# A change to a kernel

A Trainium2 kernel in Tile. Each change is traced through the code before it is run; then its result is given, and at the end why.

## The inputs

From the reference program:

~~~python
D_MODEL = 1024
BATCH = 1
SEQ = 1024
DEPTH = 2
N_META = 16
CHUNK = 64
N_PAD = (-N_META) % CHUNK
DN_HEADS = 4
DN_HEAD_DIM = 128
DN_WIDTH = DN_HEADS * DN_HEAD_DIM
SC_GROUPS = 4
SC_WIDTH = D_MODEL - DN_WIDTH
MIX_WIDTH = DN_WIDTH + SC_WIDTH
DN_CONV = 3
SC_CONV = 3
D_FF = ((-(-8 * D_MODEL // 3) + 255) // 256) * 256
RMS_EPS = 1e-6
L2_EPS = 1e-6
IN_SIZES = (3 * DN_WIDTH, DN_WIDTH, 2 * DN_HEADS, 2 * DN_HEADS, SC_WIDTH, SC_WIDTH, SC_WIDTH)
IN_WIDTH = 4 * DN_WIDTH + 4 * DN_HEADS + 3 * SC_WIDTH
kernel_name = "hymba_gdn_shortconv_encoder"
_drawn_inputs = setup_inputs
def setup_inputs(seed: int = 0) -> dict:
    key = jax.random.key(seed)
    ks = jax.random.split(key, 16)
    f32 = jnp.float32
    x = jax.random.normal(ks[0], (BATCH, SEQ, D_MODEL), f32)
    meta_tokens = jax.random.normal(ks[1], (N_META, D_MODEL), f32)
    norm1_w = 1.0 + 0.01 * jax.random.normal(ks[2], (DEPTH, D_MODEL), f32)
    w_in = jax.random.normal(ks[3], (DEPTH, D_MODEL, IN_WIDTH), f32) * D_MODEL ** -0.5
    conv_qkv_w = jax.random.normal(ks[4], (DEPTH, DN_CONV, 3 * DN_WIDTH), f32) * DN_CONV ** -0.5
    a_log = jnp.log(jax.random.uniform(ks[5], (DEPTH, 2, DN_HEADS), f32, minval=1.0, maxval=16.0))
    dt = jnp.exp(jax.random.uniform(ks[6], (DEPTH, 2, DN_HEADS), f32,
                                    minval=math.log(1e-3), maxval=math.log(1e-1)))
    dt_bias = dt + jnp.log(-jnp.expm1(-dt))
    dn_norm_w = 1.0 + 0.01 * jax.random.normal(ks[7], (DEPTH, DN_HEAD_DIM), f32)
    sc_conv_w = jax.random.normal(ks[8], (DEPTH, SC_CONV, SC_WIDTH), f32) * SC_CONV ** -0.5
    w_out = jax.random.normal(ks[9], (DEPTH, MIX_WIDTH, D_MODEL), f32) * MIX_WIDTH ** -0.5
    norm2_w = 1.0 + 0.01 * jax.random.normal(ks[10], (DEPTH, D_MODEL), f32)
    w_gate_up = jax.random.normal(ks[11], (DEPTH, D_MODEL, 2 * D_FF), f32) * D_MODEL ** -0.5
    w_down = jax.random.normal(ks[12], (DEPTH, D_FF, D_MODEL), f32) * D_FF ** -0.5
    final_norm_w = 1.0 + 0.01 * jax.random.normal(ks[13], (D_MODEL,), f32)
    return {"x": x, "meta_tokens": meta_tokens, "norm1_w": norm1_w, "w_in": w_in,
            "conv_qkv_w": conv_qkv_w, "a_log": a_log, "dt_bias": dt_bias,
            "dn_norm_w": dn_norm_w, "sc_conv_w": sc_conv_w, "w_out": w_out,
            "norm2_w": norm2_w, "w_gate_up": w_gate_up, "w_down": w_down,
            "final_norm_w": final_norm_w}
def setup_inputs(seed=0):
    import zlib
    import numpy as np
    out = dict(_drawn_inputs(seed))
    spreads = {}
    factors = {'meta_tokens': 2.865,
     'norm1_w': 3.116,
     'dn_norm_w': 8.0,
     'norm2_w': 6.153,
     'final_norm_w': 5.486}
    for name, (base, spread) in spreads.items():
        noise = np.random.default_rng([zlib.crc32(name.encode()), seed]).standard_normal(out[name].shape)
        drawn = base * np.exp(spread * noise) if base else spread * noise
        out[name] = __import__('jax').numpy.asarray(drawn.astype(out[name].dtype))
    for name, factor in factors.items():
        out[name] = (out[name] * factor).astype(out[name].dtype)
    return out
~~~

## The kernel

This version passes the check below. Parts that the changes do not touch are left out, as marked.

~~~python
from contextlib import ExitStack
import concourse.bass as bass
import concourse.tile as tile
from concourse import mybir
from concourse._compat import with_exitstack
F32 = mybir.dt.float32
F32R = mybir.dt.float32r
BF16 = mybir.dt.bfloat16
AF = mybir.ActivationFunctionType
ALU = mybir.AluOpType
DEPTH = 2
D = 1024
KT = 8
NMETA = 16
L = 1040
# ... lines 16 to 32 left out
def trunk(ctx: ExitStack, tc: tile.TileContext, xT, w_in, w_ba, w_out, w_gu, w_dn,
          par_d, alog_d, dtb_d, cst_d, eye_d, out):
    nc = tc.nc
    sb = ctx.enter_context(tc.tile_pool(name="sb", bufs=1))
# ... lines 37 to 49 left out
    def c4k(tag="c"):
        return sb.tile([128, L], F32, tag="c", bufs=2, name=nm(tag))
# ... lines 52 to 62 left out
    def after(ins, prev):
        if prev is not None:
            tc.add_manual_dep(ins.ins, prev.ins.name, dep, reason="order")
        return ins
# ... lines 67 to 70 left out
    tt = nc.vector.tensor_tensor
# ... lines 72 to 85 left out
    jobs, jobs2, jobs3 = [], [], []
# ... lines 87 to 91 left out
            return f()
        here = tc.cur_priority
        at_prio(cell[0])
        r = f()
        cell[0] = tc.cur_priority
        at_prio(here)
        return r
    def wsplit(src, hi, lo, raw=None):
        kk = src.shape[1]
        if raw is None:
            raw = wp.tile([128, WK, 128], F32, tag="raw", bufs=2, name=nm("raw"))
        dma(raw[:, 0:kk, :], src)
        whi_done[0] = hasten(wpr, lambda: act(out=hi, in_=raw[:, 0:kk, :], func=AF.Copy))
        whi_done[1] = hasten(wpr, lambda: tt(out=lo, in0=raw[:, 0:kk, :], in1=hi.bitcast(F32), op=ALU.subtract))
    def wload(src, nk):
        res = []
        step = min(nk, WK)
        for k0 in range(0, nk, step):
            kk = min(step, nk - k0)
            hi = wp.tile([128, WK, 128], F32R, tag="whi", name=nm("whi"))
            lo = wp.tile([128, WK, 128], F32R, tag="wlo", name=nm("wlo"))
            wsplit(src[:, k0:k0 + kk, :], hi[:, 0:kk, :], lo[:, 0:kk, :])
            for k in range(kk):
# ... lines 115 to 121 stand in the diff
            ps = (pool or pacc)()
            K = len(xs)
            here = tc.cur_priority
            if mmp[0] is not None:
                at_prio(mmp[0])
            ks = order if order and n1 == L else range(K)
            for i, k in enumerate(ks):
                (wh, wl), (xh, xl) = ws[k], xs[k]
                mm(ps[:, :n], wh, xh[:, n0:n1], start=(i == 0), stop=False)
                mm(ps[:, :n], wh, xl[:, n0:n1], start=False, stop=False)
                last_mm[0] = mm(ps[:, :n], wl, xh[:, n0:n1], start=False, stop=(i == K - 1))
            ends_.append(last_mm[0])
            if mmp[0] is not None:
                mmp[0] = tc.cur_priority
                at_prio(here)
# ... lines 137 to 143 stand in the diff
            for q in (jobs, jobs2, jobs3):
                f = q.pop(0) if q else None
                if f is not None:
                    f()
    def split_scaled(h, wcol, xh, xl):
        act(out=xh, in_=h, func=AF.Copy, scale=wcol)
        return stt(out=xl, in0=h, scalar=wcol, in1=xh.bitcast(F32), op0=ALU.mult, op1=ALU.subtract)
    def add_sq(h, ss, first, add=nc.vector.tensor_tensor, dve=False, prev=None):
        if first:
            after(act(out=ss, in_=h, func=AF.Square), prev)
        else:
            sq = c4k("sq")[:, 0:h.shape[1]]
            if dve:
                after(tt(out=sq, in0=h, in1=h, op=ALU.mult), prev)
            else:
                after(act(out=sq, in_=h, func=AF.Square), prev)
            add(out=ss, in0=ss, in1=sq, op=ALU.add)
    cols = {}
    def finish_rstd(ss, chunks):
        for j, (n0, n1) in enumerate(chunks):
            n = n1 - n0
            ps = bank("abb"[j])
            mm(ps[:, :n], ones, ss[:, n0:n1], start=True, stop=True)
            act(out=ss[:, n0:n1], in_=ps[:, :n], func=AF.Sqrt, scale=1.0 / D, bias=cols["eps"])
            nc.vector.reciprocal(out=ss[:, n0:n1], in_=ss[:, n0:n1])
    def finish_bc(ss, n0, n1, dst, ps=None, r=None):
        e = (n1 - n0) // 4
        sums = ps is None
        ps = bank("a") if sums else ps
        for j in range(4 if sums else 0):
            mm(ps[32 * j:32 * j + 32, 0:e], ones[:, 0:32], ss[:, n0 + e * j:n0 + e * j + e], start=True, stop=True, skip_group_check=True)
        r = (c4k("r") if r is None else r)[:, 0:e]
        act(out=r, in_=ps[:, 0:e], func=AF.Sqrt, scale=1.0 / D, bias=cols["eps"])
        nc.vector.reciprocal(out=r, in_=r)
        dma(dst[:, 0:e], r.rearrange("(a b) c -> a b c", b=32)[:, 0, :])
        if 4 * e == L:
            dma(ss[:, n0:n1], dst.rearrange("a e -> (a e)").partition_broadcast(128))
        else:
            dma(ss[:, n0:n1].rearrange("p (a e) -> p a e", a=4), dst[:, 0:e].partition_broadcast(128))
    S = [(("a0", "a1", "a2"), "a3"), (("b0", "b1", "b2"), "b3")]
    def new_x(tags):
        (t0, t1, t2), r = tags
        A, B, C = big(t0, F32R), big(t1, F32R), big(t2, F32R)
        R = [row(r, F32R, 3) for _ in range(3)] + [row(r + "f", F32R)]
        return [(A[:, k, :], B[:, k, :]) for k in range(4)] + [(C[:, k, :], R[k]) for k in range(4)]
    x = new_x(S[0])
    h0 = [big(S[1][0][0]), big(S[1][0][1])]
    ss = row("rstd")
# ... lines 192 to 201 left out
    for j, (n0, n1) in enumerate(FULL):
# ... lines 203 to 217 left out
    sqs = [sqs[:, i, :] for i in range(4)] + [c4k("sq") for _ in range(2)]
# ... lines 219 to 223 left out
        return tt(out=sqs[i], in0=hv[m], in1=hv[m], op=ALU.mult)
    def first_sums():
        order = (0, 4, 1, 5, 2, 6, 3, 7)
        for i0 in (0, 2, 4, 6):
            ready = [square(i, order[i]) for i in (i0, i0 + 1)]
            for i in (i0, i0 + 1):
                for j in range(4):
                    one = mm(fps[32 * j:32 * j + 32, 0:260], ones[:, 0:32], sqs[i][:, 260 * j:260 * j + 260], start=(i == 0), stop=(i == KT - 1), skip_group_check=True)
                    if i == i0 and j == 0:
                        after(one, ready[1])
# ... lines 234 to 243 left out
    nc.vector.memset(sel, 0.0)
    nc.vector.memset(sel[:, 3:4], 1.0)
    tt(out=sel2, in0=ident[:, 0:16], in1=ident[:, 32:48], op=ALU.add)
    for j in (2, 3):
        tt(out=sel2, in0=sel2, in1=ident[:, 32 * j:32 * j + 16], op=ALU.add)
    dma(misc, cst_d[:, C_MISC:C_MISC + 1])
    mask16 = misc[:, 0:1]
    cols["eps"] = epsc
    alog = sb.tile([128, 2, 8], F32, name="alog")
    dtb = sb.tile([128, 2, 8], F32, name="dtb")
    dma(alog, alog_d.partition_broadcast(128))
    dma(dtb, dtb_d.partition_broadcast(128))
    hsrc = xT
    for l in range(DEPTH):
        last = l == DEPTH - 1
        X, Y = S[l % 2], S[1 - l % 2]
        pcol = lambda c: par[:, l * P_L + c:l * P_L + c + 1]
        pcol2 = lambda c, n: par[:, l * P_L + c:l * P_L + c + n]
        rstd = ss
        base = tc.cur_priority
        o0 = 16 if last else 0
        ochunks = TAIL if last else FULL
        def inproj(i, evac, pool=None, chunks=FULL, order=None):
            ws = pre.pop(i) if i in pre else wload(w_in[l, i], KT)
# ... lines 268 to 274 stand in the diff
                nc.vector.tensor_copy(t[:, n0:n1], ps)
            return f
        def trow():
            return row(Y[1], F32, 3)
        def conv(src, dst, wc, prev=None):
            after(act(out=dst, in_=src, func=AF.Copy, scale=pcol(wc + 1)), prev)
            stt(out=dst[:, 1:L], in0=src[:, 0:L - 1], scalar=pcol(wc), in1=dst[:, 1:L], op0=ALU.mult, op1=ALU.add)
            stt(out=dst[:, 0:L - 1], in0=src[:, 1:L], scalar=pcol(wc + 2), in1=dst[:, 0:L - 1], op0=ALU.mult, op1=ALU.add)
        szd = dram.tile([4, 128, L], F32, name=nm("szd"))
        yd = dram.tile([4, 128, L], F32, name=nm("yd"))
        vkd = dram.tile([9, 128, 2, 512], F32, name=nm("vkd"))
        aqd = dram.tile([9, 2, 128, 512], F32, name=nm("aqd"))
        gd = dram.tile([72, 128], F32, name=nm("gd"))
        rnd = dram.tile([8, L], F32, name=nm("rnd"))
        od = dram.tile([9, 128, 512], F32, name=nm("od"))
        hd = dram.tile([KT, 128, L], F32, name=nm("hd"))
        m0d = dram.tile([2, 2, 4, 16, 16], F32, name=nm("m0d"))
        rsd = [dram.tile([4, 260], F32, name=nm("rsd")) for _ in range(2)]
        off = sb.tile([128, 2, 128], F32, tag="off", name=nm("off"))
        dma(off.rearrange("p a b -> p (a b)"), cst_d[:, C_NF:C_NF + 256])
        gt = big("P0")
        wr = gt[:, 3, 0:128].rearrange("p (k m) -> p k m", k=8)
        wb = gt[:, 3, 128:384].rearrange("p (k m) -> p k m", k=8)
        bat = gt[:, 0, :]
# ... lines 299 to 310 left out
        def gates():
            tt(out=bat, in0=bat, in1=rstd, op=ALU.mult)
# ... lines 313 to 367 left out
        kq = {"q": big(Y[0][1]), "k": big(Y[0][0])}
        QT, KTt = kq["q"], kq["k"]
        def normalise(dst, l2, r):
# ... lines 371 to 375 left out
            for h in range(H):
                bc = c4k("bc")
                qdma(bc, rnd[r + h].partition_broadcast(128))
                tt(out=dst[:, h, :], in0=dst[:, h, :], in1=bc, op=ALU.mult)
        def k_out(c, prev):
# ... lines 381 to 383 left out
            for h in range(H):
                after(nc.tensor.transpose(ps[:, h * 128:(h + 1) * 128], KTt[:, h, s0:s0 + 128], ident), prev if h == 0 else None)
# ... lines 386 to 405 left out
        Pd, Pv = [], []
# ... lines 407 to 410 left out
        def chunk_g(c):
            if not Pd:
                Pd.extend(sb.tile([128, 4 * L], F32, tag=f"P{d}", name=nm("P")) for d in range(2))
                Pv.extend(p[:, 0:4096].rearrange("p (q i) -> p q i", i=128) for p in Pd)
                p_ = sb.tile([128, 4 * L], F32, tag=Y[0][2], name=nm("ptm"))
                ptm.extend(p_[:, 512 * i:512 * i + 512].rearrange("p (h i) -> p h i", h=4) for i in range(8))
            n, s0 = span(c)
            for d in (dirs0 if c == 0 else (0, 1)):
                gr = ptm[(2 * c + d) % 8]
                adma(gr[0:n, :, 0:n], gd[36 * d + 4 * c:36 * d + 4 * c + 4, 0:n].partition_broadcast(n))
                for h in range(H):
                    stt(out=gr[0:n, h, 0:n], in0=gr[0:n, h, 0:n], scalar=nGb[0:n, d, c, h:h + 1], in1=off[0:n, d, 0:n], op0=ALU.subtract, op1=ALU.add)
                act(out=gr[0:n, :, 0:n], in_=gr[0:n, :, 0:n], func=AF.Exp, scale=-1.0)
                if c > 0 or not last:
                    adma(dtd[c, d].rearrange("p (h i) -> p h i", h=4)[0:n, :, 0:n], gr[0:n, :, 0:n])
        def chunk_p(c):
            n, s0 = span(c)
            kk = bank("b").rearrange("p (h i) -> p h i", h=4)
            for h in range(H):
                end = mm(kk[:, h, 0:n], KTt[:, h, s0:s0 + 128], KTt[:, h, s0:s0 + n], start=True, stop=True)
                if h == 0:
                    after(end, last_mm[0])
            k_out(c, end)
            for d in (dirs0 if c == 0 else (0, 1)):
                gr = ptm[(2 * c + d) % 8]
                P0 = t2k("p0")[0:16, :, 0:16] if c == 0 else None
                dst = P0 if c == 0 else Pv[d][:, 4 * c - 4:4 * c, :]
                tt(out=dst, in0=kk[0:n, :, 0:n], in1=gr[0:n, :, 0:n], op=ALU.mult)
                if c == 0:
                    dma(m0d[d, 0].rearrange("h j i -> j h i"), P0)
                    def meta(d=d):
                        mt = t2k("mt").rearrange("p a b -> p (a b)")[0:4].rearrange("p (w a b) -> p w a b", w=2, a=16)
                        Wm, Zm = mt[:, 0], mt[:, 1]
                        Tm = t2k("mt").rearrange("p a b -> p (a b)")[0:4, 0:256].rearrange("p (a b) -> p a b", a=16)
                        dma(Wm, m0d[d, 0])
                        dma(Zm, eye_d[0:4, :, :][:, 0:16, 0:16])
                        for s in (range(15, 0, -1) if d == 0 else range(0, 15)):
                            r0, r1, a0, a1 = (0, s, s, 16) if d == 0 else (s + 1, 16, 0, s + 1)
                            sh = [4, r1 - r0, a1 - a0]
                            ptt(out=Tm[:, r0:r1, a0:a1], in0=Wm[:, r0:r1, s:s + 1].to_broadcast(sh), in1=Zm[:, s:s + 1, a0:a1].to_broadcast(sh), op=ALU.mult)
                            ptt(out=Zm[:, r0:r1, a0:a1], in0=Zm[:, r0:r1, a0:a1], in1=Tm[:, r0:r1, a0:a1], op=ALU.subtract)
                        dma(m0d[d, 1], Zm)
                        pack(Z0[d][:, 0:16], m0d[d, 1])
                    metas.append(meta)
            if c in (0, 5) and metas:
                metas.pop(0)()
        def chunk_a0():
            qk = bank("b")
            low(lambda: [mm(qk[32 * h:32 * h + 32, 0:16], KTt[:, h, 0:32], QT[:, h, 0:16], start=True, stop=True, skip_group_check=True) for h in range(H)])
            for d in range(2):
                dt_ = t2k("dt")[:, 0, 0:16]
                nc.vector.memset(dt_, 0.0)
                pack(dt_, dtd[0, d].rearrange("p (h i) -> h p i", h=4)[:, 0:16, 0:16])
                tt(out=at0[d][:, 0:16], in0=qk[:, 0:16], in1=dt_, op=ALU.mult)
        def chunk_a(c):
            if c == 0:
                return None if last else chunk_a0()
            n, s0 = span(c)
            qk = bank("b").rearrange("p (h i) -> p h i", h=4)
            low(lambda: [mm(qk[0:n, h, 0:n], KTt[:, h, s0:s0 + n], QT[:, h, s0:s0 + n], start=True, stop=True) for h in range(H)])
            for d in (0, 1):
                dt_ = t2k("dt")
                adma(dt_[0:n, :, 0:n], dtd[c, d].rearrange("p (h i) -> p h i", h=4)[0:n, :, 0:n])
                tt(out=dt_, in0=qk[0:n, :, 0:n], in1=dt_[0:n, :, 0:n], op=ALU.mult)
                dma(aqd[c, d], dt_.rearrange("p a b -> p (a b)"))
        B = [slice(32 * b, 32 * b + 32) for b in range(4)]
        inv = {}
        def sub_start():
            tile_ = big(Y[0][2]).rearrange("p a b -> p (a b)")
            inv["W"], inv["X"] = tile_[:, 0:2048], tile_[:, 2048:4096]
            W, Xi = (inv[n].rearrange("p (d a b) -> p d a b", d=2, a=32) for n in "WX")
            dg = [c4k("x")[:, 0:1024].rearrange("p (a b) -> p a b", a=32) for _ in range(2)]
# ... lines 483 to 489 stand in the diff
            Tm = c4k("Tm")
            for j in range(0, 31):
                sh = [128, 2, 31 - j, j + 1]
                t = Tm[:, 0:2 * sh[2] * sh[3]].rearrange("p (d a b) -> p d a b", d=2, a=sh[2])
                tt(out=t, in0=W[:, :, j + 1:32, j:j + 1].to_broadcast(sh), in1=Xi[:, :, j:j + 1, 0:j + 1].to_broadcast(sh), op=ALU.mult)
                tt(out=Xi[:, :, j + 1:32, 0:j + 1], in0=Xi[:, :, j + 1:32, 0:j + 1], in1=t, op=ALU.subtract)
        def invert():
# ... lines 497 to 505 stand in the diff
            pairs = [(0, 0, 1), (0, 2, 3), (1, 3, 2), (1, 1, 0)]
# ... lines 507 to 517 stand in the diff
            def view(t, c):
                return t.rearrange("p (q c) -> p q c", c=c)
            banks_ = {}
            def first(part):
                if part == 0:
                    banks_["1"] = [view(bank("f"), 32) for _ in halves]
                pss = banks_["1"]
                def turn(q):
                    out = []
                    for i in range(2):
                        out += [mm(pss[i][B[s ^ 2 * i], q, :], Pv[d][B[f], 16 * i + q, B[s]], XB[d][B[f], 16 * i + q, :], **kw) for (d, f, s) in pairs]
                    return out
                low(lambda: [turn(q) for q in range(8 * part, 8 * part + 8)][0][0], True)
                if part == 1:
                    act(out=QS[:, halves[0], :], in_=pss[0], func=AF.Copy, scale=-1.0)
                    act(out=QS[H64[0], halves[1], :], in_=pss[1][H64[1]], func=AF.Copy, scale=-1.0)
                    act(out=QS[H64[1], halves[1], :], in_=pss[1][H64[0]], func=AF.Copy, scale=-1.0)
            def second_third(qs, part):
                if part == 0:
                    banks_["2"] = [view(bank(t), 32) for t in "bf"]
                ps2, ps3 = banks_["2"]
                def turn(q):
                    out = [mm(ps2[B[f], q - qs.start, :], QS[B[s], q, :], Pv[d][B[s], q, B[s]], **kw) for (d, f, s) in pairs]
                    return out + [mm(ps3[B[s], q - qs.start, :], Pv[d][B[s], q, B[s]], QS[B[s], q, :], **kw) for (d, f, s) in (pairs[0], pairs[2])]
                low(lambda: [turn(q) for q in range(qs.start + 8 * part, qs.start + 8 * part + 8)][0][0], True)
                if part == 0:
                    return
                for d, f, s in (pairs[0], pairs[2]):
                    fo = 32 * (f % 2)
                    nc.vector.tensor_copy(XF[B[s], qs, fo:fo + 32], ps3[B[s]])
                for i, (d, f, s) in enumerate(pairs):
                    if i % 2:
                        act(out=Pv[d][B[f], qs, B[s]], in_=ps2[B[f]], func=AF.Copy)
                    else:
                        nc.vector.tensor_copy(Pv[d][B[f], qs, B[s]], ps2[B[f]])
            eights = [slice(8 * i, 8 * i + 8) for i in range(4)]
            def fourth():
                pss = [view(bank("fb"[i % 2]), 64) for i in range(4)]
                def turns(i):
                    out = []
                    for q in range(8):
                        for j in (i, i + 1):
                            for d in range(2):
                                F_, S_ = H64[d], H64[1 - d]
                                out.append(mm(pss[j][S_ if j == i else F_, q, :], Pv[d][F_, 8 * j + q, S_], XF[F_, 8 * j + q, :], **kw))
                    return out
                low(lambda: [turns(i) for i in (0, 2)][0][0], True)
                for j in range(4):
                    if j % 2 == 0:
                        act(out=XS[:, eights[j], :], in_=pss[j], func=AF.Copy, scale=-1.0)
                    else:
                        act(out=XS[H64[0], eights[j], :], in_=pss[j][H64[1]], func=AF.Copy, scale=-1.0)
                        ts(out=XS[H64[1], eights[j], :], in0=pss[j][H64[0]], scalar1=-1.0, scalar2=None, op0=ALU.mult)
            def fifth():
                pss = [view(bank("fb"[i % 2]), 64) for i in range(4)]
                def turns(i):
                    out = []
                    for q in range(8):
                        for j in (i, i + 1):
                            for d in range(2):
                                F_, S_ = H64[d], H64[1 - d]
                                out.append(mm(pss[j][F_ if j == i else S_, q, :], XS[S_, 8 * j + q, :], Pv[d][S_, 8 * j + q, S_], **kw))
                    return out
                low(lambda: [turns(i) for i in (0, 2)][0][0], True)
                for j in range(4):
                    for d in range(2):
                        F_, S_ = H64[d], H64[1 - d]
                        to, ps = Pv[d][F_, eights[j], S_], pss[j][F_ if j % 2 == 0 else S_]
                        if d == 0:
# ... lines 587 to 593 stand in the diff
            if which not in l2s:
                l2s[which] = bank("f")
            for j, (n0, n1) in enumerate([(260 * j, 260 * j + 260) for j in range(4)]):
                one = mm(l2s[which][32 * j:32 * j + 32, :n1 - n0], sel[:, 3 - q:35 - q], sq_[:, n0:n1], start=(q == 0), stop=(q == 3), skip_group_check=True)
                if j == 0:
                    after(one, last_mm[0])
            if q == 3 and which == "k":
                normalise(KTt, l2s["k"], 4)
            elif q == 3:
                query_lengths(l2s["q"])
        def query_lengths(l2):
            r4 = t2k("r4").rearrange("p a b -> p (a b)")[:, 0:260]
            nc.vector.tensor_copy(r4, l2[:, 0:260])
            for h in range(H):
                qdma(rnd[h].rearrange("(a c) -> a c", a=4), r4.rearrange("(a b) c -> a b c", b=32)[:, h, :])
            rows = t2k("rows").rearrange("p a b -> p (a b)")[:, 0:128]
            nc.gpsimd.memset(rows, 0.0)
            for h in range(H):
                qdma(rows[9 * h:9 * h + 1, 0:16], rnd[h:h + 1, 0:16])
                qdma(rows[9 * h + 1:9 * h + 9, :], rnd[h, 16:L].rearrange("(c p) -> c p", p=128))
            def turn():
                ps = pa()
                low(lambda: nc.tensor.transpose(ps[:, 0:128], rows, ident))
                ts(out=g[:, 0].rearrange("p c h -> p h c"), in0=ps[:, 0:36].rearrange("p (h c) -> p h c", h=4), scalar1=HD * EPS, scalar2=HD * EPS * EPS, op0=ALU.mult, op1=ALU.add)
                if not last:
                    m0_col(2, g[:, 0, 0, :])
            jobs.append(turn)
        def lengths(which, q, row_, buf):
            act(out=row_, in_=row_, func=AF.Silu)
            act(out=buf, in_=row_, func=AF.Square)
            jobs.append(lambda: sums(which, q, buf))
# ... lines 625 to 629 left out
        if l == 0:
            opened = [trow(), trow()]
            ws = [pre.pop(4), pre.pop(5)]
            for n0n1 in FULL:
                for t, w, pool in zip(opened, ws, (None, lambda: bank("f"))):
                    dense(w, x, [n0n1], to_row_late(t), pool)
                    if n0n1[1] == L and pool is None:
                        first_sums()
                        gate_rows()
        for pos, i in enumerate(seq):
            hh = pos % 4
            if pos == 2:
                evp[0] = base - 60000
            lov[0] = pos > 3
            late = pos < (2, 1)[l]
            if pos < len(opened):
                t = opened[pos]
            else:
                t = trow()
                inproj(i, to_row_late(t) if late else to_row(t))
            if late:
                tt(out=t, in0=t, in1=rstd, op=ALU.mult)
            dst = (QT if i < 4 else KTt)[:, hh, :]
# ... lines 653 to 673 stand in the diff
        def z_tile(m):
            t = trow()
            inproj(12 + m, to_row(t), chunks=ochunks)
            t = t[:, o0:L]
            act(out=t, in_=t, func=AF.Silu)
            ts(out=t, in0=t, scalar1=pcol(P_DN), scalar2=None, op0=ALU.mult)
            dma(szd[m][:, o0:L], t)
        def low(f, hold=False):
            here = tc.cur_priority
            at_prio(mmp[0])
            one = f()
            if hold:
                after(one, last_mm[0])
            mmp[0] = tc.cur_priority
            at_prio(here)
        def v_store(i, v, c0):
            ps = pa()
            if c0 == 0:
                low(lambda: nc.tensor.transpose(ps[:, 0:128], v[:, 0:128], ident))
                vm = t2k("vm")[0:32, 0, :]
                here = tc.cur_priority
                at_prio(evp[0])
                nc.vector.tensor_copy(vm, ps[0:32, 0:128])
                evp[0] = tc.cur_priority
                at_prio(here)
                dma(vkd[0, 0:32, 0, i * 128:(i + 1) * 128], vm)
            else:
                vt = v[:, 16 + 128 * (c0 - 1):16 + 128 * (c0 + 3)]
                for c in range(4):
                    low(lambda: nc.tensor.transpose(ps[:, c * 128:(c + 1) * 128], vt[:, 128 * c:128 * c + 128], ident))
                act(out=vt, in_=ps, func=AF.Copy)
                adma(vkd[c0:c0 + 4, :, 0, i * 128:(i + 1) * 128].rearrange("c p e -> p c e"), vt.rearrange("p (c e) -> p c e", c=4))
        ca = [0, 1, 8, 2, 7, 3, 6, 4, 5]
        for i in range(4):
            t = trow()
            inproj(8 + i, to_row(t))
            v = trow() if i % 2 == 0 else row(Y[1] + "f")
            conv(t, v, P_CV + 3 * (8 + i))
            act(out=v, in_=v, func=AF.Silu)
            jobs.extend([lambda i=i, v=v, c0=c0: v_store(i, v, c0) for c0 in (0, 1, 5)])
        def sc_tile(i):
            t0 = trow()
            inproj(16 + 3 * i, to_row(t0))
# ... lines 717 to 723 stand in the diff
            conv(t0, t2, P_SC + 3 * i)
            if i < 3:
                t1 = trow()
                inproj(18 + 3 * i, to_row(t1), chunks=ochunks)
                tt(out=t2[:, o0:L], in0=t2[:, o0:L], in1=t1[:, o0:L], op=ALU.mult)
                dma(yd[i][:, o0:L], t2[:, o0:L])
            else:
                tt(out=t2, in0=t2, in1=rstd, op=ALU.mult)
                inproj(18 + 3 * i, times(t2), chunks=ochunks, order=(4, 5, 6, 7, 0, 1, 2, 3))
            return t2
        y3 = None
        for j, q in enumerate((4, 5, 0, 6, 7, 1, 2, 3)):
            lov[0] = j < 2
# ... lines 737 to 743 stand in the diff
                z_tile(q - 4)
        mmp[0] = None
        evp[0] = None
        assert not (jobs or jobs2 or jobs3)
        top = tc.cur_priority
        rec = sb.tile([128, 4 * L], F32, tag=Y[0][2], name=nm("rec"))
        O = QT
        St = [t2k("S") for _ in range(2)]
        qso = [t2k("qs") for _ in range(2)]
        vvs = [c4k("vv") for _ in range(2)]
        bk = [[bank("f"), bank("f")], [bank("b"), bank("b")]]
        fin = row(Y[1] + "f")
        nfin = [0]
        done = set()
        read = {}
        def v4(t, p=128):
            return t[0:p].rearrange("p (h e) -> p h e", h=4)
        ready, ends = [{}, {}], [None, None]
        def scan_step(d, c, first, final, tied=False, behind=None):
            n, s0 = 128, 16 + 128 * (c - 1)
            base = d * 2048
            V, K, A, sz = (rec[:, base + 512 * i:base + 512 * i + 512].rearrange("p (h e) -> p h e", h=4) for i in range(4))
            dma(V[0:n].rearrange("p h e -> p (h e)"), vkd[c, 0:n, 0, :])
# ... lines 767 to 769 left out
            Zs = [Pv[d][:, (c - 1) * 4 + h, :] for h in range(4)]
# ... lines 771 to 775 left out
            def gm(*args, **kw):
                one = mm(*args, **kw)
                if opened[0] is not None and tied:
                    after(one, ready[1 - d].get(opened[0]) if tied == 1 else ends[1 - d])
                if opened[0] == "A":
                    after(one, behind)
# ... lines 782 to 786 left out
            if first:
                r = V
            else:
# ... lines 790 to 794 left out
                for h in range(H):
                    ready[d]["B"] = stt(out=r[0:n, h, :], in0=ks[0:n, h, :], scalar=negE[0:n, d, c, h:h + 1], in1=V[0:n, h, :], op0=ALU.mult, op1=ALU.add)
            qs = None
            if not first:
                qs = qso[d]
                for h in range(H):
                    gm(b1[0:n, h, :], QT[:, h, s0:s0 + n], St[d][:, h, :], start=True, stop=True)
                for h in range(H):
                    act(out=qs[0:n, h, :], in_=b1[0:n, h, :], func=AF.Copy, scale=negE[0:n, d, c, h:h + 1])
            yield
            vr = b1
            group("B")
# ... lines 807 to 821 left out
            if not final:
                for h in range(H):
                    if first:
# ... lines 825 to 828 left out
            if c not in done:
                done.add(c)
                if first:
                    act(out=vs.rearrange("p h e -> p (h e)"), in_=pof, func=AF.Copy)
                else:
                    tt(out=vs, in0=po, in1=qs, op=ALU.subtract)
                dma(od[c], vs.rearrange("p h e -> p (h e)"))
            else:
                finalize(c, n, s0, pof, qs, sz)
        def meta_step(d, tied=False, behind=None):
# ... lines 839 to 843 left out
            vn, qs = vv[:, 0:128], qso[d].rearrange("p h e -> p (h e)")[:, 0:128]
            P = [slice(32 * h, 32 * h + 32) for h in range(H)]
            J = [slice(32 * h, 32 * h + 16) for h in range(H)]
            def heads(ps, lhs, rhs, ph=None, start=True, stop=True):
                for h in range(H):
                    one = mm(ps[P[h], 0:128], lhs(h), rhs(h), start=start, stop=stop, skip_group_check=True)
                    if h == 0 and ph and tied:
                        after(one, ready[1 - d].get(ph) if tied == 1 else ends[1 - d])
                    if h == 0 and ph == "A":
                        after(one, behind)
                ends[d] = one
            if d == 0:
                dma(K, vkd[0, 0:32, 1, :].rearrange("t (h e) -> h t e", h=4))
                yield
                heads(b1, lambda h: Z0[0][J[h], :], lambda h: V[J[h], :], "B")
# ... lines 859 to 866 left out
                if tied:
                    after(one, ready[1].get("C") if tied == 1 else ends[1])
# ... lines 869 to 872 left out
            ready[d]["B"] = stt(out=vn, in0=b0[:, 0:128], scalar=m0[:, 1:2], in1=V, op0=ALU.mult, op1=ALU.add)
            heads(b1, lambda h: QT[:, h, 0:32], lambda h: St[d][:, h, :])
            act(out=qs, in_=b1[:, 0:128], func=AF.Copy, scale=m0[:, 1:2])
            yield
            heads(b1, lambda h: Z0[1][J[h], :], lambda h: vn[J[h], :], "B")
# ... lines 878 to 885 left out
            tt(out=o, in0=b1[:, 0:128], in1=qs, op=ALU.subtract)
# ... lines 887 to 895 left out
        def finalize(c, n, s0, pof, qs, sz):
# ... lines 897 to 901 left out
            tt(out=o, in0=o, in1=qs[0:n], op=ALU.subtract)
# ... lines 903 to 916 left out
        for group in order:
            steps = []
            for i, (d, s) in enumerate(group):
                c, tied, behind = s if d == 0 else 8 - s, len(group) > 1 and 1 + i, ends_[-3] if s == 8 else None
                steps.append(meta_step(d, tied, behind) if c == 0 else scan_step(d, c, s == 0, s == (8, nb - 1)[d], tied, behind))
# ... lines 922 to 940 left out
        for i in range(4):
# ... lines 942 to 944 left out
            yt.append(t)
            ys.append((yh[:, i, :], row(X[1], F32R, 3) if i < 3 else row(X[1] + "f", F32R)))
        for j, (n0, n1) in enumerate(chunks):
            for t, (hi, lo) in zip(yt, ys):
                after(act(out=hi[:, n0:n1], in_=t[:, n0:n1], func=AF.Copy), read.get((1, 2)) if j and not last else None)
                tt(out=lo[:, n0:n1], in0=t[:, n0:n1], in1=hi[:, n0:n1].bitcast(F32), op=ALU.subtract)
        def add_h(m, then=None):
            def f(ps, n0, n1):
                tt(out=hr[m][:, n0:n1], in0=ps, in1=hr[m][:, n0:n1], op=ALU.add)
                if then is not None:
                    then(n0, n1)
            return f
        def next_norm(m, xm, wcol, ss):
            def f(n0, n1):
                split_scaled(hr[m][:, n0:n1], wcol, xm[0][:, n0:n1], xm[1][:, n0:n1])
                add_sq(hr[m][:, n0:n1], ss[:, n0:n1], m == 0)
# ... lines 961 to 967 left out
        NB = 2 * E
        cut = [o0 + E * i for i in range(5)]
        hcut = [[(cut[1], cut[2]), (cut[2], cut[3])], [(cut[0], cut[1]), (cut[3], cut[4])]]
        for (n0, n1) in hcut[0] + hcut[1]:
# ... lines 972 to 981 left out
        ss = row("rstd")
        def out_part(z, m):
# ... lines 984 to 987 left out
            else:
                sq = c4k("sq")[:, 0:NB].rearrange("p (g e) -> p g e", g=2)
                act(out=sq, in_=v, func=AF.Square)
                tt(out=sv, in0=sv, in1=sq, op=ALU.add)
# ... lines 992 to 1033 left out
        def prod(ps, w, t, j, first, stop=True, prev=None):
            nk = w[0].shape[1]
            for k in range(nk):
                cs = slice(CW * j, CW * j + CW)
                th, tl = (t[0][k], t[1][k]) if isinstance(t[0], list) else (t[0][:, k, :], t[1][:, k, :])
                one = mm(ps[:, :CW], w[0][:, k, :], th[:, cs], start=first and k == 0, stop=False, skip_group_check=True)
                if prev is not None and k == 0:
                    after(one, prev)
# ... lines 1042 to 1061 left out
        def early_weights(i):
            f, q = EARLY[i]
            A = raw4("raw")
            dma(A, w_gu[l, f, 0, :, 4 * q:4 * q + 4, :])
            ew[f, q] = w_op(A, True)
        def early_part(f, q):
            w = ew.pop((f, q))
            if q == 0:
                early[f] = (row(Y[1], F32, 3), row(X[1], F32, 3)) if f < 3 else (row((X, Y)[f % 2][1] + "f"), c4k())
# ... lines 1071 to 1135 left out
        def behind(ins):
            return after(ins, read_out.get(at[0] - 2))
# ... lines 1138 to 1147 left out
        def s_raw(n):
            r = n // 2
            if ("S", r) not in dw:
                dw["S", r] = row(Y[1], F32, 3) if r < 3 else c4k("S") if r < 5 else row(X[1] + "f")
# ... lines 1152 to 1164 left out
        def s_under(f):
            adds = []
            for i, n in enumerate({18: range(0, 4), 19: range(4, 8), 20: (8, 9), 21: (10, 11)}.get(f, ())):
# ... lines 1168 to 1180 left out
                adds.append((S, S, o))
# ... lines 1182 to 1201 left out
        def t_raw(i):
            return dw["B"][:, 7 * NB:8 * NB] if i == 8 else dw["Tr"][:, NB * i:NB * i + NB]
        def b_room(n=1):
# ... lines 1205 to 1211 left out
            return dw["B"][:, c0:c0 + n * NB]
# ... lines 1213 to 1244 left out
        for n in range(12):
            under[n + (15 if last else 3)].append(lambda n=n: s_sum("S2", n))
            under[n + 49].append(lambda n=n: s_sum("S3", n))
        for t in range(4, NP * 7):
            u = max(0, 4 * (t // 3 - 1) - 1 + t % 3)
            under[max(0, u - 4)].append(lambda t=t: t_load(t))
            under[u].append(lambda t=t: t_pair(t))
        for u in range(LEAD, len(UNITS)):
            under[u - LEAD].append(lambda u=u: w_unit(u))
# ... lines 1254 to 1271 left out
        def halves(t, n):
# ... lines 1273 to 1275 left out
        def block_rows():
            rows.extend(row(Y[1], F32R, 3) for _ in range(3))
            rows.append(row(X[1], F32R, 3))
            us.extend(row(X[1], F32, 3) for _ in range(2))
        def block_operands(late):
            (b11, c11), (b12, c12), (b21, c21), (b22, c22) = ([t.bitcast(F32) for t in quarter(k, j)] for k in (0, 2) for j in (0, 1))
            va, vb = (t.rearrange("p (k e) -> p k e", k=2) for t in halves(c4k("t"), 2 * E))
            x, cx, y, cy = (b22, c22, b12, c12) if late else (b12, c12, b11, c11)
            def put(n, v):
                h, w = (t.rearrange("p (k e) -> p k e", k=2) for t in halves(rows[n], 2 * E))
# ... lines 1286 to 1289 left out
            after(tt(out=va, in0=x, in1=y, op=ALU.subtract), gate[0])
# ... lines 1291 to 1296 left out
        def row_end(f, g, u, adds):
# ... lines 1298 to 1303 left out
            for to, r, o in adds:
                after(tt(out=to, in0=r, in1=o, op=ALU.add), row_done if f < FT - 1 else row_before)
# ... lines 1306 to 1312 left out
        for f in range(FT):
# ... lines 1314 to 1326 left out
            if even:
                keep = c4k("keep")
                s4 = keep[:, 0:512].rearrange("p (k m) -> p k m", k=4)
            elif odd:
# ... lines 1331 to 1333 left out
                smt = c4k("sm")
# ... lines 1335 to 1375 left out
            def block():
                P = [pbank(), ps["c", 1] if NJ == 2 else pbank(), ps["c", 0]]
                A, (B, C, D) = kw, bw
                def bp(b, w, k, t, first=False):
                    wh, wl = (v[:, k:k + 2, :] for v in w)
                    for i in range(2):
                        mm(P[b][:, :E], wh[:, i, :], t[0][:, i, :], start=first and i == 0, stop=False, skip_group_check=True)
# ... lines 1383 to 1389 left out
                bp(2, B, 0, TB[0], True)
                tt(out=d22, in0=c, in1=d21, op=ALU.add)
                bp(1, B, 2, TB[1], True)
# ... lines 1393 to 1453 left out
            if f == NE:
                gate.append(row_before)
# ... lines 1456 to 1460 left out
        dw["B"] = flat(Y[0][1])
# ... lines 1462 to 1467 left out
        def plain_row(f):
            u = dw.pop(("u", f))
            del held["u", f], held["v", f]
# ... lines 1471 to 1473 left out
            rest.append((ax[:, f, :], lo))
        wds = []
        fin_w = []
        def last_weights(m):
            if not fin_w:
                fin_w.append(flat(Y[0][2], F32R)[:, 0:4096].rearrange("p (m k e) -> p m k e", m=8, k=4))
                rows = [row(Y[1], F32R, 3) for _ in range(3)] + [row(Y[1] + "f", F32R)]
                fin_w.append([r[:, 512 * q:512 * q + 512].rearrange("p (k e) -> p k e", k=4) for r in rows for q in range(2)])
            hi, lo = fin_w[0][:, m], fin_w[1][m]
            wsplit(w_dn[l, m, :, 0:NF, :], hi, lo, raw4(("raw", "ck2")[m % 2]))
            wds.append([(hi[:, k], lo[:, k]) for k in range(4)])
# ... lines 1485 to 1488 left out
        for i in range(NF):
            u = (42, 44, 46, 70)[i]
            under[u - 3].append(lambda i=i: plain_load(i))
            under[u].append(lambda i=i: plain_row(i))
        for u, (p, b, m) in enumerate(UNITS):
            if b == 1 and p in FIRST:
                dh, z = FIRST[p]
                q = 4 * dh + m
                after(dma(half(hr[q][:, o0:L], z), half(hd[q][:, o0:L], z)), begun[u - 2])
# ... lines 1498 to 1526 left out
        ss = row("rstd")
# ... lines 1528 to 1532 left out
        else:
            def last_scale(n0, n1, ps, e):
                r = c4k("r")[:, 0:e]
                act(out=r, in_=ps[:, 0:e], func=AF.Sqrt, scale=1.0 / D, bias=cols["eps"])
# ... lines 1537 to 1551 left out
            for (n0, n1) in FIN:
# ... lines 1553 to 1555 left out
                def summed(v, first, end):
                    for j in range(4):
                        mm(ps[32 * j:32 * j + 32, 0:e], ones[:, 0:32], v[:, e * j:e * j + e], start=first, stop=end, skip_group_check=True)
                for m in range(KT):
# ... lines 1560 to 1563 left out
                    else:
                        summed(sv, True, False)
                        sq = c4k("sq")[:, 0:n1 - n0]
                        act(out=sq, in_=h, func=AF.Square)
                        summed(sq, False, True)
# ... lines 1569 to 1581 left out
def layout(**inp):
# ... lines 1583 to 1592 left out
    for i in range(4):
        for base in (2576, 3088, 2064):
            order.append(wi[:, :, base + 128 * i:base + 128 * i + 128])
# ... lines 1596 to 1627 left out
def kernel(**inputs):
# ... lines 1629 to 1634 left out
    for name in _NAMES:
        arrays[f"in_{name}"] = lay[name]
        args.append(nc.dram_tensor(f"in_{name}", lay[name].shape, mybir.dt.from_np(lay[name].dtype), kind="ExternalInput").ap())
    args.append(nc.dram_tensor("out_0", (8, 128, 1024), F32, kind="ExternalOutput").ap())
# ... lines 1639 to 1643 left out
~~~

## The check

Each version is built for the chip and then run in the instruction-level simulator with its race detector on. The run must end, and the outputs must be finite and agree with the reference within bounds. A version can fail by a data race, a semaphore race, a deadlock, NaN or inf, wrong values, a read of memory that it has not written, or a refusal by the build. The simulator fills memory that was never written with NaN and refuses most reads of bytes that still belong to an earlier tile. Tile gives a tile its slot at its first write; tiles of one tag take their slots in the order in which the code first writes them, while other ready work may be reordered; a deadlock over slots is found when the kernel is built.

## Change 1, to the kernel above

~~~diff
--- before.py
+++ after.py
@@ -115,7 +115,7 @@
                 res.append((hi[:, k, :], lo[:, k, :]))
         return res
     last_mm = [None]
-    ends_ = []
+    ends_, evacs = [], []
     def dense(ws, xs, chunks, evac, pool=None, order=None):
         for (n0, n1) in chunks:
             n = n1 - n0
@@ -137,7 +137,7 @@
             here = tc.cur_priority
             if evp[0] is not None:
                 at_prio(evp[0])
-            evac(ps[:, :n], n0, n1)
+            evacs.append(evac(ps[:, :n], n0, n1))
             if evp[0] is not None:
                 evp[0] = tc.cur_priority
                 at_prio(here)
@@ -268,7 +268,7 @@
             dense(ws, x, chunks, evac, pool, order)
         def to_row(t):
             def f(ps, n0, n1):
-                tt(out=t[:, n0:n1], in0=ps, in1=rstd[:, n0:n1], op=ALU.mult)
+                return tt(out=t[:, n0:n1], in0=ps, in1=rstd[:, n0:n1], op=ALU.mult)
             return f
         def to_row_late(t):
             def f(ps, n0, n1):
@@ -483,7 +483,11 @@
             for d in range(2):
                 dma(Xi[:, d], eye_d)
                 for b in range(4):
-                    act(out=dg[d][B[b]], in_=Pv[d][B[b], :, B[b]], func=AF.Copy)
+                    if d == 0:
+                        act(out=dg[d][B[b]], in_=Pv[d][B[b], :, B[b]], func=AF.Copy)
+                    else:
+                        nc.vector.tensor_copy(dg[d][B[b]], Pv[d][B[b], :, B[b]])
+            for d in (1, 0):
                 nc.vector.transpose(out=W[:, d] if d == 0 else W[:, d].rearrange("p r c -> p c r"), in_=dg[d].rearrange("p q i -> p i q"))
         def substitute():
             W, Xi = (inv[n].rearrange("p (d a b) -> p d a b", d=2, a=32) for n in "WX")
@@ -497,9 +501,9 @@
             Xi = inv["X"].rearrange("p (d a b) -> p d a b", d=2, a=32)
             XB = [c4k("e")[:, 0:1024].rearrange("p (q c) -> p q c", q=32) for _ in range(2)]
             ZB = inv["W"].rearrange("p (d q i) -> p d q i", d=2, q=32)
-            for d in range(2):
+            def turn_back(d):
                 rows, cols = (Xi[:, d], Xi[:, d].rearrange("p i c -> p c i"))[::1 - 2 * d]
-                nc.vector.transpose(out=XB[d].rearrange("p q c -> p c q"), in_=cols)
+                after(nc.vector.transpose(out=XB[d].rearrange("p q c -> p c q"), in_=cols), evacs[-1])
                 nc.vector.transpose(out=ZB[:, d].rearrange("p q i -> p i q"), in_=rows)
                 for b in range(4):
                     act(out=Pv[d][B[b], :, B[b]], in_=ZB[B[b], d], func=AF.Copy)
@@ -507,11 +511,12 @@
             XF = inv["W"].rearrange("p (q c) -> p q c", q=32)
             QS = inv["X"][:, 0:1024].rearrange("p (q c) -> p q c", q=32)
             XS = inv["X"].rearrange("p (q c) -> p q c", q=32)
-            for d, f, s in (pairs[0], pairs[2]):
-                fo, so = 32 * (f % 2), 32 * (s % 2)
-                nc.vector.tensor_copy(XF[B[f], :, fo:fo + 32], XB[d][B[f]])
-                nc.vector.tensor_copy(XF[B[s], :, so:so + 32], XB[d][B[s]])
-                nc.vector.memset(XF[B[f], :, so:so + 32], 0.0)
+            def fill():
+                for d, f, s in (pairs[0], pairs[2]):
+                    fo, so = 32 * (f % 2), 32 * (s % 2)
+                    nc.vector.tensor_copy(XF[B[f], :, fo:fo + 32], XB[d][B[f]])
+                    nc.vector.tensor_copy(XF[B[s], :, so:so + 32], XB[d][B[s]])
+                    nc.vector.memset(XF[B[f], :, so:so + 32], 0.0)
             halves = [slice(0, 16), slice(16, 32)]
             H64 = [slice(0, 64), slice(64, 128)]
             kw = dict(start=True, stop=True, skip_group_check=True)
@@ -587,7 +592,7 @@
                             act(out=to, in_=ps, func=AF.Copy)
                         else:
                             nc.vector.tensor_copy(to, ps)
-            return ([lambda i=i: first(i) for i in range(2)] + [None] + [lambda qs=qs, i=i: second_third(qs, i) for qs in halves for i in range(2)]
+            return ([lambda: turn_back(0), lambda: (turn_back(1), fill()), None] + [lambda i=i: first(i) for i in range(2)] + [None] + [lambda qs=qs, i=i: second_third(qs, i) for qs in halves for i in range(2)]
                     + [None, fourth, None, fifth])
         l2s = {}
         def sums(which, q, sq_):
@@ -653,21 +658,15 @@
             if l == 0 and pos == 0:
                 pre[seq[2]] = wload(w_in[l, seq[2]], KT)
             conv(t, dst, P_CV + 3 * i, whi_done[0] if l == 0 and pos == 0 else None)
-            if i >= 4:
-                lengths("k", hh, dst, t)
+            lengths("kq"[i < 4], hh, dst, t)
             if pos == 2:
                 g, negG, nGb, negE, gl, bkd = gates()
             nxt = seq[pos + 1] if pos < 7 else 8
             if nxt not in pre and pos + 1 >= len(opened):
                 pre[nxt] = wload(w_in[l, nxt], KT)
             if pos == 3:
-                jobs2.extend([None, lambda: chunk_g(0)])
+                jobs2.extend([None, lambda: chunk_g(0), None, None])
                 jobs2.extend([lambda c=c: (chunk_p(c), chunk_g(c + 1)) for c in range(8)] + [lambda: chunk_p(8)])
-        for hh in range(4):
-            lengths("q", hh, QT[:, hh, :], c4k("sq"))
-        qs_ = jobs[-4:]
-        del jobs[-4:]
-        jobs.extend([None, None, None, lambda: [f() for f in qs_]])
         sub_start()
         substitute()
         mmp[0] = base + 1000000
@@ -717,7 +716,7 @@
             tt(out=t0, in0=t0, in1=rstd, op=ALU.mult)
             def times(t):
                 def f(ps, n0, n1):
-                    tt(out=t[:, n0:n1], in0=ps, in1=t[:, n0:n1], op=ALU.mult)
+                    return tt(out=t[:, n0:n1], in0=ps, in1=t[:, n0:n1], op=ALU.mult)
                 return f
             inproj(17 + 3 * i, times(t0))
             t2 = trow()
@@ -737,7 +736,7 @@
             if j == 1:
                 jobs2.extend([lambda c=c: chunk_a(c) for c in ca])
             if j == 1:
-                jobs3.extend([None] * 10 + invert())
+                jobs3.extend([None] * 7 + invert())
             if q < 4:
                 y3 = sc_tile(q)
             else:
~~~

### Trace

1. The hunks in order.
- `evacs = []` is new, and `dense` appends whatever `evac` returns.
- `to_row` and `times` now return their `tt`.
- `sub_start`: the d=1 diagonal copies move to VectorE, and the two transposes become a second loop in order (1, 0). Buffers: `dg` (tag "c"), `Pv`, `W`.
- `invert`: the loop body becomes `turn_back(d)`, with its first transpose tied to `evacs[-1]`, and the XF fill becomes `fill()`. Both become jobs. Buffers: `XB` (tag "c"), `inv["W"]`, `Pv`.
- `lengths` runs for q inside the position loop with `buf = t`. The `c4k("sq")` loop and the deferred `qs_` go away.
- `jobs2` at pos 3 gets two more `None` entries.
- `jobs3` starts with 7 `None` instead of 10.

2. Is `evacs[-1]` always usable? In `dense`, `evacs.append(evac(...))` precedes the pop of `jobs3`, so the entry belongs to the same chunk. `z_tile` and the V tiles use `to_row`, and `sc_tile` uses `to_row` and `times`, all of which return an instruction. `to_row_late` returns None, and `after` tests `if prev is not None`. The edge runs from an earlier evacuation to a later VectorE transpose, and that evacuation reads none of the transpose's outputs. No cycle arises here.

3. Is `sub_start` itself sound? `dg[1][B[b]]` is written by `tensor_copy` from SBUF `Pv[1][B[b], :, B[b]]`. Input and output start on the same partition, and one SBUF input is involved, so it is legal for VectorE. Both `dg` tiles are written before either transpose, and the "c" tag has `bufs=2`, so both fit. Each transpose reads its own `dg[d]` and writes `W[:, d]`. Reversing them changes no value.

4. Does the split of `invert` keep its order? `ZB` and `XF` alias `inv["W"]`. The jobs run `turn_back(0)`, then `turn_back(1), fill()`, then `None`, then `first(0)`. Each `turn_back` copies `ZB` into `Pv` before `fill` overwrites W, and `first` reads `XB` and `Pv` afterwards. `XB` gets its slot at the first transpose, and `fill` and `first` are its readers. Queue length: before, 10 + 2+1+4+4 = 21; now 7 + 3+2+1+4+4 = 21. `fifth` keeps its place, so the final assert on `jobs3` is unaffected.

5. Does `lengths("q", hh, dst, t)` overwrite something live? `conv(t, dst, ...)` is traced before it, so the Square into `t` is ordered behind conv's three reads. `t` then lives until the `sums` job, popped at the next tile's first chunk; the tag of `trow` is given 3. The k path already had this form. At q = 3 the job runs on the first V tile's first chunk and calls `query_lengths`, after `gates()` at pos 2 has made `g`. `l2s["q"]` takes a bank "f" earlier, at pos 5. The scan opens two of tag "f" at once, and the next printed user of "f" is `first`, much later. Nothing wrong shows.

6. Now the `jobs2` count. The extend is inside `if pos == 3:`, after that position's `inproj`. New entries: 0 `None`, 1 `chunk_g(0)`, 2 `None`, 3 `None`, 4 to 11 `(chunk_p(c), chunk_g(c + 1))` for c = 0 to 7, and 12 `chunk_p(8)`. That is 13; before it was 2 + 9 = 11. One entry is popped per chunk of `dense`, and only pos 4, 5, 6 and 7 remain before `sub_start()`. The removed q loop contained no `dense`, and no printed line drains `jobs2`.

7. How many chunks has FULL? Its definition is left out. The Trainium skill's page on PSUM bounds a matmul output to one bank, 512 fp32 columns, so 1040 needs at least 3. `finish_rstd` indexes `"abb"[j]` over its chunks, which admits at most 3. Each V tile queues exactly three `v_store` jobs, and the removed code put three `None` before `qs_`, a one-tile delay at three per tile. The printed evidence says 3, though a FULL of four chunks of 260 is not excluded outright.

8. Run it at 3.
- pos 4: entry 0 (with `normalise` of k from `jobs`), entry 1, entry 2.
- pos 5: entry 3, entry 4 (`chunk_p(0)`), entry 5 (`chunk_p(1)`).
- pos 6: `chunk_p(2)`, `chunk_p(3)`, `chunk_p(4)`.
- pos 7: `chunk_p(5)`, `chunk_p(6)`, `chunk_p(7)` with `chunk_g(8)`.

That is twelve pops, and entry 12 is still queued. The old list ended at entry 10, with one pop spare. So `sub_start()` and `substitute()` are traced first, and `chunk_p(8)` comes on the first chunk of V tile 8.

9. What does `sub_start` then read? `Pv[d][B[b], :, B[b]]` spans all 32 q. `chunk_p(c)` writes `Pv[d][:, 4 * c - 4:4 * c, :]`, so q 28 to 31 come only from `chunk_p(8)`. In layer 0 the tiles of tags P0 and P1 are fresh. Bytes 28·128·4 = 14336 up to 16384 of each row have no writer in program order before the copy. P0 previously held `gt = big("P0")`. Tile orders accesses as traced, so `chunk_p(8)`'s `tt` becomes a write after the copy's read and cannot rescue it.

10. Does it lock up first? `tile_ = big(Y[0][2])` shares a tag with `ptm`, whose last reader is now `chunk_p(8)`. The diagonal copies read `Pv` and write `dg`, and need neither `ptm` nor `tile_`. `chunk_p(8)` may follow them, free `ptm`, and let the DMA into Xi start. The V tile's matmuls do not read `tile_`. No certain cycle shows; a deadlock would need a queue order that the printed lines do not force.

11. Weighing. Steps 2 to 5 leave nothing against the other hunks. The fault is the two extra `None` entries: thirteen jobs against twelve pops, if FULL has three chunks. It would be met on every schedule, as a read of the last four blocks of `Pv` before anything writes them. Deadlock over tag `Y[0][2]` ranks second, and NaN in the result would only follow the refused read. A four-chunk FULL would give sixteen pops and let the version pass. The forecast is a read of memory not written, or still another tile's.

Verdict before the run: it reads memory that it has not written, or goes out of bounds (chance of passing: 33 in 100).

### Result

The version read memory that it had not written, or went out of bounds.

~~~text
RuntimeError: Attempt to read data for sbuf tensor P_105_837 (id: 85) accessed memory that's partially uninitialized
~~~

## Trying a fix

Steps 8 and 9 found it. The tile `P_105_837` (id 85) in the message is likely one of `Pd`, named by `nm("P")`; "partially uninitialized" fits q 28 to 31, which `chunk_p(8)` writes too late. The repair here drops one of thirteen entries; one extra `None` can stay.

~~~diff
--- before.py
+++ after.py
@@ -666,5 +666,5 @@
                 pre[nxt] = wload(w_in[l, nxt], KT)
             if pos == 3:
-                jobs2.extend([None, lambda: chunk_g(0), None, None])
+                jobs2.extend([None, lambda: chunk_g(0), None])
                 jobs2.extend([lambda c=c: (chunk_p(c), chunk_g(c + 1)) for c in range(8)] + [lambda: chunk_p(8)])
         sub_start()
~~~

With twelve entries and three pops at each of positions 4 to 7, `chunk_p(8)` runs on the last chunk of position 7, before `sub_start()`, so every q of `Pv` has a traced writer. No pop is spare, so the count rests on FULL having three chunks, which the failure supports. The deferred `turn_back` jobs and the longer life of `t` now meet the check for the first time; a slot deadlock or wrong values there is the remaining risk. Chance of passing: 82 in 100.

The patched version passed the check.

The pass confirms that one fewer entry lets `chunk_p(8)` come before the diagonal copies; no other hunk was tested alone, and the patched version was not run on a chip. The patch cures the fault and adds no manual dependency. It gives up one of the two added `None` entries, one chunk of delay for the `chunk_p` jobs. Popping `jobs2` empty before `sub_start()` would be another place, untried. The deferred `turn_back` jobs and the longer life of `t` did not meet the whole check for the first time here: the failing version had already been built with them, and what was new was the simulator's run past the refused read.

## Why change 1 failed

The rule: by the check's text, a read of memory that the version has not written fails it; and Tile orders accesses to the same bytes as the code traces them, so a writer traced after the reader does not help. Before the change, 11 entries met 12 pops, so `chunk_p(8)` was traced before the copies in `sub_start`.

A chip would be harmed too: by the code, the inversion would take its diagonal blocks for the last chunk from stale bytes (not run).

The trace in hindsight. Steps 6 to 9 decided it, and their count holds.

The count of three chunks rested on left-out lines; step 7 inferred it from `"abb"[j]` and the removed three `None`. The failure rules out four, which would give 16 pops, and the patched version, with 12 entries, passes as three predicts; two would give only 8 pops. Step 10's doubt about a deadlock over `Y[0][2]` is settled as far as this: the build of the failing version ended and the simulator reached the read. The patched version keeps the split `invert`, the early q lengths and the VectorE copies, so what steps 2 to 5 found sound passes there as well, together rather than hunk by hunk.

To carry over. When entries are added to a job queue popped once per chunk, count the entries up to each job against the pops left before the first reader of what that job writes.
